# A change to a kernel

A Trainium2 kernel in raw Bass. Each change is traced through the code before it is run; then its result is given, and at the end why.

## The inputs

From the reference program:

~~~python
D_MODEL = 1024
BATCH = 1
SEQ = 256
DEPTH = 2
DEC_BATCH = 8
DEC_SEQ = 8
PAST_LEN = 2048
PAGE_SIZE = 128
N_A_LAYERS = DEPTH // 2
N_B_LAYERS = DEPTH - N_A_LAYERS
SSM_EXPAND = 2
D_INNER = SSM_EXPAND * D_MODEL
SSM_HEAD_DIM = 64
SSM_HEADS = D_INNER // SSM_HEAD_DIM
SSM_GROUPS = 8
SSM_HEADS_PER_GROUP = SSM_HEADS // SSM_GROUPS
D_STATE = 128
CONV_W = 4
CONV_DIM = D_INNER + 2 * SSM_GROUPS * D_STATE
IN_PROJ_DIM = D_INNER + CONV_DIM + SSM_HEADS
SSD_CHUNK = 128
HEAD_DIM = 64
DIL_PATTERNS = ((128, 1), (512, 4), (2048, 16))
N_DIL = len(DIL_PATTERNS)
HEADS_PER_BRANCH = D_MODEL // (2 * HEAD_DIM)
KV_PER_BRANCH = 2
Q_PER_KV = HEADS_PER_BRANCH // KV_PER_BRANCH
N_Q_HEADS = N_DIL * HEADS_PER_BRANCH
N_KV_HEADS = N_DIL * KV_PER_BRANCH
ATTN_OUT_DIM = HEADS_PER_BRANCH * HEAD_DIM
WIN_MAX = max(w for w, _ in DIL_PATTERNS)
WIN_BUF = min(WIN_MAX, PAST_LEN)
ROPE_DIM = HEAD_DIM // 4
ROPE_THETA = 500000.0
Q_BLOCK = 128
PEER_HEADS = 8
PEER_N_KEYS = 128
~~~

The reference program's inputs, by name, type and shape:

~~~text
x_prompt: float32 [1, 256, 1024]
x_sample: float32 [8, 8, 1024]
state_conv: float32 [1, 8, 3, 4096]
state_ssm: float32 [1, 8, 32, 64, 128]
cache_k: float32 [8, 2048, 6, 64]
cache_v: float32 [8, 2048, 6, 64]
p_prompt: float32 [2, 1, 256, 256]
p_sample: float32 [2, 8, 8, 256]
norm_mix: float32 [2, 1024]
norm_ffn: float32 [2, 1024]
norm_ple: float32 [2, 1024]
ssm_w_in: float32 [1, 1024, 6176]
ssm_conv_w: float32 [1, 4, 4096]
ssm_conv_b: float32 [1, 4096]
ssm_dt_bias: float32 [1, 32]
ssm_a_log: float32 [1, 32]
ssm_d: float32 [1, 32]
ssm_norm: float32 [1, 2048]
ssm_w_out: float32 [1, 2048, 1024]
kv_norm: float32 [1024]
w_kv: float32 [1024, 768]
k_norm: float32 [64]
w_q: float32 [1, 1024, 1536]
q_norm: float32 [1, 64]
w_o: float32 [1, 512, 1024]
peer_w_query: float32 [2, 1024, 2048]
peer_sub_keys: float32 [2, 2, 128, 128]
peer_u: float32 [2, 16384, 1024]
peer_v: float32 [2, 16384, 1024]
ple_w_proj: float32 [2, 256, 1024]
ple_w_gate: float32 [2, 1024, 1024]
~~~

## The kernel

This version passes the check below. Parts that the changes do not touch are left out, as marked.

~~~python
import numpy as np
import concourse.bass as bass
import concourse.mybir as mybir
from concourse.alu_op_type import AluOpType as ALU
from contextlib import ExitStack
ACT = mybir.ActivationFunctionType
AX = mybir.AxisListType
F32 = mybir.dt.float32
U32 = mybir.dt.uint32
I32 = mybir.dt.int32
D = 1024
KD = D // 128
NTOK = 320
ROWS = (128, 128, 64)
OFF = (0, 128, 256)
GROUP_TILES = {"P": (0, 1), "S": (2,)}
ALL = (0, 1, 2)
DEC_B, DEC_T, PAST = 8, 8, 2048
D_INNER, CONV_DIM, HEADS, GROUPS, HG, HP, NS = 2048, 4096, 32, 8, 4, 64, 128
# ... lines 20 to 29 left out
C_ID, C_TRI, C_STRICT, C_TRIS, C_STRICTS, C_ONES, C_BM, C_ID2, C_IOTA, C_END = 0, 128, 256, 384, 448, 512, 640, 648, 712, 728
def shape_constants():
# ... lines 32 to 36 left out
    k, s = k[:64], s[:, :64]
    same = k // DEC_T == s // DEC_T
    c[:64, C_TRIS:C_TRIS + 64] = (k <= s) & same
# ... lines 40 to 45 stand in the diff
DILATION = (1, 4, 16)
WINDOW = (128, 512, 2048)
NQH, NKH = 24, 6
# ... lines 49 to 51 left out
def attention_masks():
    q = np.arange(128)[:, None]
    parts = []
# ... lines 55 to 77 left out
    return np.stack([np.cos(ang), np.sin(ang)], axis=2).transpose(1, 0, 2, 3).reshape(128, 48).astype(np.float32)
class Signal:
    def __init__(self, sem, counts):
        self.sem, self.n, self.counts = sem, 0, counts
    def mark(self, key=None, by=1):
        self.n += by
        if key is not None:
            self.counts[key] = self.n
        return self.sem, by
    def at(self, key):
        return self.sem, self.counts[key]
# ... lines 89 to 94 left out
def build(nc, I, O, counts):
# ... lines 96 to 98 left out
    with ctx:
        sb = lambda name, shape, dt=F32: ctx.enter_context(nc.sbuf_tensor(name, shape, dt))
        signals = {}
        def signal(name):
            if name not in signals:
                if name not in counts:
                    counts[name] = AnyCount()
                signals[name] = Signal(ctx.enter_context(nc.semaphore(name)), counts[name])
            return signals[name]
        cst = sb("cst", [128, C_END])
        h = sb("h", [128, 3, D])
        u = sb("u", [128, 3, D])
        uT = sb("uT", [128, 16, NTOK])
# ... lines 112 to 117 left out
        ones = cst[:, C_ONES:C_ONES + 128]
        def area(base, *shape):
            n = int(np.prod(shape))
            v = arena[:, base:base + n]
            if len(shape) == 2:
                v = v.rearrange("p (a b) -> p a b", a=shape[0])
            if len(shape) == 3:
                v = v.rearrange("p (a b c) -> p a b c", a=shape[0], b=shape[1])
            return v
# ... lines 127 to 141 left out
        def full_at(key):
            b, n = jobs.get(key, (0, 1))
            return bank_full[b].sem, n
        def filled(eng, key):
            eng.wait_ge(*full_at(key))
            return banks[:, jobs.get(key, (0, 1))[0], :]
# ... lines 148 to 152 left out
        def advance(steps, n=None):
            for _ in steps if n is None else range(n):
                if n is not None:
                    next(steps, None)
# ... lines 157 to 159 left out
        def plan_weight(key, matrix, row0, col0, cols, rows=512):
# ... lines 161 to 197 left out
        def load_weights(sp, upto):
            while load_sent[0] < upto:
                i = load_sent[0]
                if i >= NW:
                    sp.wait_ge(*full_at(last_user[i - NW]))
                sp.dma_start(slot_view(i), loads[i][0]).then_inc(*w_ready[i % NW].mark(by=16))
# ... lines 204 to 206 left out
        dt, da, dtmp, dtmp2, dtmp3 = (small[:, 104 + 96 * i:200 + 96 * i].rearrange("p (t g) -> p t g", t=3) for i in range(5))
        a_bc = small[:, 584:616]
        dtb_bc = small[:, 616:648]
        d_bc = small[:, 648:680]
        ex = small[:, 680:968].rearrange("p (t g) -> p t g", t=3)
# ... lines 212 to 215 left out
        xs = [area(11264, D_INNER), area(11264 + D_INNER, D_INNER), area(29440, D_INNER)]
        btok = area(17408, 3, 1024)
        T0 = 20480
# ... lines 219 to 223 left out
        w_dt = area(T0 + 6768, 8, 32)
# ... lines 225 to 228 left out
        seg_l = area(T0, 2, 4, 128)
        dec = area(T0 + 1024, 2, 512)
        xdt = area(T0 + 2048, 2, 256)
        xdtt = area(T0 + 2560, 2, 256)
# ... lines 233 to 244 stand in the diff
        BLOCKS = (128, 128, 64)
        PSLOTS = 14
        LEAD = 6
# ... lines 248 to 368 left out
        h_in = [signal(f"h_loaded{t}") for t in range(3)]
        gain_in = [signal(f"gain_loaded{i}") for i in range(2)]
        cst_in = signal("constants_loaded")
# ... lines 372 to 378 stand in the diff
        squares = signal("squares_summed")
        u_ready = signal("u_normalised")
        sk_in = signal("sub_keys_loaded")
        prow_in = signal("ple_rows_loaded")
        gathered = [signal(f"rows_gathered{k}") for k in range(PSLOTS)]
# ... lines 384 to 394 left out
        act_done, dve_done, pool_done = signal("scalar_result"), signal("vector_result"), signal("pool_result")
        def stepper(eng, order):
            def s(ins, sig=None, key=None):
                sig = sig or order
                ins.then_inc(*sig.mark(key))
                eng.wait_ge(sig.sem, sig.n)
            def freeing(ins, key):
                ins.then_inc(*free(key))
                eng.wait_ge(*freed(key))
            return s, freeing
        def step_of(t, g):
            return t * GROUPS + g
        def tri_of(t):
# ... lines 408 to 413 stand in the diff
            return ap.unsqueeze(1).to_broadcast([ap.shape[0], n, ap.shape[1]])
        def heads(ap):
            return ap.rearrange("p (h d) -> p h d", d=64)
# ... lines 417 to 434 left out
        def _(pe):
            def transposes(key, pieces):
                bank = claim(pe, key)
                for col, src in pieces:
                    r, c = src.shape[0], src.shape[-1]
                    mm = pe.transpose(bank[0:c, col:col + r], src, ident[0:r, 0:r])
                mm.then_inc(*full(key))
# ... lines 442 to 448 left out
            def norm_taken(key, tiles=ALL):
                for t in tiles:
                    for half in range(2):
                        pe.wait_ge(*freed(("uT", key, t, half)))
# ... lines 453 to 455 left out
            def project_block(key, n, kchunks, tiles=ALL):
                acc = {t: claim(pe, (key, n, t)) for t in tiles}
# ... lines 458 to 469 left out
            pe.wait_ge(*cst_in.at("cst"))
            norm_transposes("mix0")
            pe.wait_ge(dtw_in.sem, 16)
# ... lines 473 to 480 stand in the diff
            for half in range(2):
                transposes(("rows", half), [(j * 29, conv_rows[:, (16 * half + j) * 128:(16 * half + j + 1) * 128])
# ... lines 483 to 492 left out
            for n in range(8):
                w = [weight(pe, ("xbc", n, half), ("xbc", 4 * n + 3)) for half in range(2)]
                for j in range(4):
                    acc = claim(pe, ("xbc", 4 * n + j))
# ... lines 497 to 502 left out
            for q in range(8):
                for j in range(4):
                    pe.wait_ge(*pool_done.at(("newrow", 4 * q + j)))
                transposes(("newst", q), [(j * 128, newT[:, 4 * q + j, :]) for j in range(4)])
# ... lines 507 to 515 stand in the diff
                for i in range(2):
# ... lines 517 to 533 stand in the diff
                tok = slice(OFF[t], OFF[t] + R)
                pe.wait_ge(*dve_done.at(("seg", t, g)))
                bank = claim(pe, ("seg", t, g))
# ... lines 537 to 545 left out
            def scan_back(t, g):
                R, x = ROWS[t], step_of(t, g) % 2
                if t == 1:
                    pe.wait_ge(*freed(("state", 0, g)))
                    bank = claim(pe, ("inter", t, g))
                    pe.matmul(bank[:, 0:256], bcT[:, 8 + g, OFF[t]:OFF[t] + R], hT[:, g, :], start=True, stop=True)\
                      .then_inc(*full(("inter", t, g)))
                pe.wait_ge(*dve_done.at(("m", t, g)))
                pe.wait_ge(*pool_done.at(("xdt", t, g)))
# ... lines 555 to 597 left out
            def first_scores(q):
                for b in range(4 * q, 4 * q + 4):
                    pe.wait_ge(*freed(("q", b)))
                scores(0, 0, [q])
            def after_sample_turn(g):
# ... lines 603 to 607 left out
                    project_block("out", g, 16, (0,))
                if g == 2:
                    pe.wait_ge(*freed(("sk", 0)))
                    norm_transposes("ffn0", (0,))
                if 2 <= g < 6:
                    first_queries(g - 2)
                if 3 <= g < 7:
                    first_scores(g - 3)
            for q in range(6):
                for t in range(3):
                    pe.wait_ge(*freed(("tok", q, t)))
            pe.wait_ge(*dve_done.at("da"))
            pe.wait_ge(*dve_done.at(("silu", CONV_BLKS - 1)))
# ... lines 621 to 629 stand in the diff
                rows, k = slice(64 * (hd % 2), 64 * (hd % 2) + 64), hd // 2
                mm = pe.matmul(bank[rows, k * 8:(k + 1) * 8], da[0:64, 2, hd:hd + 1].to_broadcast([64, 64]),
                               cst[0:64, C_BM:C_BM + 8], start=True, stop=True)
            mm.then_inc(*full("ec"))
            scan_front(0, 0)
            for n in range(3 * GROUPS):
                if n >= 2 * GROUPS:
                    sample_turn(n - 2 * GROUPS)
                if n + 1 < 3 * GROUPS:
                    scan_front(*divmod(n + 1, GROUPS))
                scan_back(*divmod(n, GROUPS))
                if n % GROUPS == 0 and n > 0:
                    turn_rows(n // GROUPS - 1)
                if n >= 2 * GROUPS:
                    after_sample_turn(n - 2 * GROUPS)
            turn_rows(2)
            def turn_indices(l, t):
                pe.wait_ge(*dve_done.at(("expert", l, t, HPT[t] // 2 - 1)))
                transposes(("idx", l, t), [(0, pick1[:, 0:HPT[t] * TOPK])])
            def finish_select(l, t):
                turn_indices(l, t)
                yield
# ... lines 652 to 748 left out
            def prompt_scores(t, hd):
                r, j = divmod(hd, 4)
                rows, K = slice(64 * r, 64 * r + 64), 128 * (t + 1)
# ... lines 752 to 797 left out
            def sample_scores(p):
                for c in range(7):
                    pe.wait_ge(*freed(("kc", p, c)))
                for c in range(4):
                    bank = claim(pe, ("ss", p, c))
                    for b2 in range(2):
                        rows, q = slice(64 * b2, 64 * b2 + 64), qst[:, :, 2 * p + b2, :]
# ... lines 805 to 819 left out
            def sample_values(p):
# ... lines 821 to 826 left out
                for b2 in range(2):
                    rows = slice(64 * b2, 64 * b2 + 64)
# ... lines 829 to 926 left out
            def late():
# ... lines 928 to 930 left out
                for n in range(2):
                    acc = {t: claim(pe, ("late_out", n, t)) for t in (1, 2)}
# ... lines 933 to 1021 left out
        def _(sp):
            def load_gain(i, name, row, last=None):
                if last is not None:
                    sp.wait_ge(*u_ready.at(last))
                sp.dma_start(gain[:, i, :], row.to_broadcast([128, D])).then_inc(*gain_in[i].mark(name, 16))
            for t in range(3):
                src = I["x_prompt"][0, OFF[t]:OFF[t] + 128, :] if t < 2 else I["x_sample"].rearrange("b s d -> (b s) d")
                sp.dma_start(h[0:ROWS[t], t, :], src).then_inc(*h_in[t].mark("x", 16))
            load_gain(0, "mix0", I["norm_mix"][0:1, :])
            sp.dma_start(cst[:, :], I["constants"]).then_inc(*cst_in.mark("cst", 16))
            sp.dma_start(w_dt, I["w_in"][:, DT_COL:DT_COL + 32].rearrange("(k p) n -> p k n", p=128)).then_inc(dtw_in.sem, 16)
# ... lines 1033 to 1040 left out
            sp.dma_start(dtb_bc, I["ssm_dt_bias"].to_broadcast([128, 32])).then_inc(vec_in.sem, 16)
            sp.dma_start(d_bc, I["ssm_d"].to_broadcast([128, 32])).then_inc(vec_in.sem, 16)
            sp.dma_start(sk_raw, I["peer_sub_keys"][0].rearrange("c k d -> k c d")).then_inc(*sk_in.mark(0, 16))
            load_gain(FFN_SLOT, "ffn0", I["norm_ffn"][0:1, :])
            load_weights(sp, load_index[("out", 0, 0)])
            for q in range(8):
                sp.wait_ge(*freed(("newst", q)))
                cols = slice(q * 512, (q + 1) * 512)
                sp.dma_start(O["prompt_conv"][0, 0, :, cols], newst[0:3, q, :]).then_inc(*newst_out.mark(by=16))
                sp.dma_start(O["sample_conv"][0, :, :, cols].rearrange("b w c -> (b w) c"), newst[3:27, q, :])\
                  .then_inc(*newst_out.mark("all", 16))
            load_weights(sp, load_index[("out", 1, 0)])
            def store_state(blk):
                sp.wait_ge(*dve_done.at(("hnew", blk)))
                sp.dma_start(O["sample_ssm"][0, :, 2 * blk:2 * blk + 2, :, :].rearrange("b h p n -> (h p) b n"),
                             hnew[:, blk % 2, :, :]).then_inc(*hnew_out[blk % 2].mark(blk, 16))
            for t in range(3):
# ... lines 1058 to 1084 stand in the diff
            def store_tokens(t):
                sp.wait_ge(*dve_done.at(("ple", 1, 1, t)))
                if t < 2:
                    sp.dma_start(O["y_prompt"][0, OFF[t]:OFF[t] + 128, :], h[:, t, :]).then_inc(stored.sem, 16)
# ... lines 1089 to 1096 left out
            for n in range(2):
                sp.wait_ge(*full_at(("late_out", n, 2)))
            sp.dma_start(masks[:, 0:768], I["masks"][:, 384:1152]).then_inc(*masks_in.mark("P", 16))
            sp.dma_start(masks[:, 768:1152], I["masks"][:, 0:384]).then_inc(*masks_in.mark("P", 16))
            def load_ple_rows(l, t, last=None):
                src = I["p_prompt"][l, 0, OFF[t]:OFF[t] + 128, :] if t < 2 else I["p_sample"][l].rearrange("b s d -> (b s) d")
                if last is not None:
                    sp.wait_ge(*full_at(("pT",) + last))
                sp.dma_start(p_rows[0:ROWS[t], :], src).then_inc(*prow_in.mark((l, t), 16))
            def store_heads(t):
                sp.wait_ge(*dve_done.at(("rope", t)))
                for name, src in (("k", qkn[:, NQH:, :].rearrange("p h d -> p (h d)")), ("v", kvs[:, t, 384:768])):
                    dst = O["prompt_" + name][0, OFF[t]:OFF[t] + 128] if t < 2 else O["sample_" + name].rearrange("b s h d -> (b s) h d")
                    sp.dma_start(dst.rearrange("t h d -> t (h d)"), src[0:ROWS[t], :]).then_inc(*stored.mark(("heads", t), 16))
            def load_cache(p, w, halves=(0, 1)):
                name, ready = ("cache_k", "cache_v")[w], (keys_in[p % 2], values_in)[w]
                for b2 in halves:
                    rows = I[name][2 * p + b2]
                    dst = key_halves[p % 2][b2] if w == 0 else cache[:, 1, 13 * b2:13 * b2 + 13, :]
                    last = key_block(p, 13 * b2 + 12) if w == 0 else dst[:, 12, :]
                    cut = lambda r, g: r[:, :, 2 * g:2 * g + 2, :].rearrange("b m h d -> m b (h d)")
                    sp.dma_start(dst[:, 0:4, :], cut(rows[PAST - 512:, :, :].rearrange("(b m) h d -> b m h d", m=128), 1))\
                      .then_inc(*ready.mark(by=16))
                    sp.dma_start(dst[:, 4:12, :], cut(rows.rearrange("(m b) h d -> b m h d", b=16)[0:8], 2))\
                      .then_inc(*ready.mark(by=16))
                    sp.dma_start(last, rows[PAST - 128:, 0:2, :].rearrange("m h d -> m (h d)")).then_inc(*ready.mark(p, by=16))
# ... lines 1123 to 1166 left out
            sp.dma_start(proj_w, I["ple_w_proj"][1].rearrange("(k p) n -> p k n", p=128)).then_inc(*last_ple_in.mark(by=16))
            for half in range(2):
                sp.dma_start(gate_w[:, 4 * half:4 * half + 4, :],
                             I["ple_w_gate"][1, half * 512:(half + 1) * 512, :].rearrange("(k p) n -> p k n", p=128))\
                  .then_inc(*last_ple_in.mark("all", 16))
# ... lines 1172 to 1182 left out
        def _(act):
# ... lines 1184 to 1206 left out
            for n in range(4):
# ... lines 1208 to 1211 left out
                if n == 0:
# ... lines 1213 to 1217 left out
                    freeing(act.activation(ngT, bank[:, 0:16], ACT.Copy), "ng")
            def conv_tanh(b):
                act.wait_ge(*dve_done.at(("conv", b)))
                s(act.activation(sg[:, b % 3, :], cacc[:, b % 3, :], ACT.Tanh, scale=0.5), act_done, ("ctanh", b))
# ... lines 1222 to 1229 stand in the diff
                s(act.activation(raw[:, b % 4, 3:259], bank[:, 0:256], ACT.Copy))
                freeing(act.activation(raw[:, b % 4, 259:347].rearrange("p (b w) -> p b w", b=8)[:, :, 3:11],
                                       bank[:, 256:320].rearrange("p (b w) -> p b w", b=8), ACT.Copy), ("xbc", b))
# ... lines 1233 to 1237 left out
            for q in range(8):
                bank = filled(act, ("newst", q))
                freeing(act.activation(newst[0:27, q, :], bank[0:27, :], ACT.Copy), ("newst", q))
# ... lines 1241 to 1247 stand in the diff
                (t, g), x = divmod(n, GROUPS), n % 2
                R = ROWS[t]
                if n >= 2:
                    act.wait_ge(*full_at(("y", (n - 2) // 8, (n - 2) % 8)))
                bank = filled(act, ("seg", t, g))
                freeing(act.activation(dec[0:R, x, 0:4 * R], bank[0:R, 0:4 * R], ACT.Exp), ("seg", t, g))
            def take_score(l, t, q):
                bank = filled(act, ("score", l, t, q))
                if q >= 2 and l == 0:
                    act.wait_ge(*dve_done.at(("gate_in", l, t, q - 2)))
                elif q >= 2:
                    if t > 0:
                        act.wait_ge(*dve_done.at(("gate_in", 1, t - 1, q)))
                elif (l, t) != (0, 0):
                    l0, t0 = UNITS[3 * l + t - 1]
                    act.wait_ge(*dve_done.at(("gate_in", l0, t0, HPT[t0] // 2 - 1)))
                freeing(act.activation(score_rows(l, q), bank.rearrange("p (j r) -> p j r", j=4), ACT.Copy), ("score", l, t, q))
# ... lines 1265 to 1267 left out
            def after_sample_turn(g):
# ... lines 1269 to 1272 left out
                if g == 2:
                    take_turned("ffn0", 0)
                if 2 <= g < 6:
                    for b in range(4 * g - 8, 4 * g - 4):
                        bank = filled(act, ("q", b))
                        freeing(act.activation(qT[:, b, 0:128], bank[:, 0:128], ACT.Copy), ("q", b))
                if 3 <= g < 7:
                    take_score(0, 0, g - 3)
            decay_exp(0)
            for n in range(3 * GROUPS):
                (t, g), x = divmod(n, GROUPS), n % 2
                R = ROWS[t]
                if t == 2:
                    for i in range(2):
                        for q in range(2):
                            bank = filled(act, ("h0T", 2 * g + i, q))
                            if g >= 1:
                                act.wait_ge(*full_at(("inter", 2, g - 1)))
# ... lines 1291 to 1295 left out
                if GROUPS < n <= 2 * GROUPS:
# ... lines 1297 to 1300 left out
                    freeing(act.activation(hfin[:, gf % 2, :], bank[:, 0:256], ACT.Copy), ("hfin", gf))
                if t == 2:
                    after_sample_turn(g)
                act.wait_ge(*dve_done.at(("gated", t, g)))
                s(act.activation(yt[0:R, x, :], z[0:R, t, g * 256:(g + 1) * 256], ACT.Square,
                                 accum_out=gvar[0:R, t, g:g + 1]), act_done, ("gsq", t, g))
            def finish_select(l, t):
                x, n = (3 * l + t) % 2, HPT[t] * TOPK
                act.wait_ge(*dve_done.at(("gate_in", l, t, HPT[t] // 2 - 1)))
                s(act.activation(pgate[:, x, 0:n], pgate[:, x, 0:n], ACT.Exp), act_done, ("gate_exp", l, t))
                yield
# ... lines 1312 to 1329 left out
            def ask_rows():
                for i in range(19):
                    if i in (2, 4, 6, 8):
# ... lines 1333 to 1335 left out
                        if m == 3:
                            act.wait_ge(*full_at(("q1", 2, 0)))
# ... lines 1338 to 1460 left out
            def chain(t):
# ... lines 1462 to 1486 left out
                for g in range(4):
                    bank = filled(act, ("qk", t, g)).rearrange("p (j r) -> p j r", j=4)
                    if g == 3:
                        dst = kT[:, :, OFF[t]:OFF[t] + R] if t < 2 else kTs
# ... lines 1491 to 1493 left out
                    else:
                        if g == 0:
                            act.wait_ge(*dve_done.at("qst_zero"))
                        for r in range(2):
                            rows = slice(64 * r, 64 * r + 64)
                            dst = qst[rows, g, :, 32 * r:32 * r + 32].rearrange("p b (j i) -> p b j i", j=4)
                            src = bank[rows, :, 0:64].rearrange("p j (b i) -> p b j i", i=8)
                            for j in range(4):
                                ins = act.activation(dst[:, :, j, :], src[:, :, j, :], ACT.Copy)
# ... lines 1503 to 1601 left out
        def _(dve):
            s, freeing = stepper(dve, dve_order)
            def tell(key):
                s(dve.tensor_copy(small[:, 1200:1201], cst[:, 0:1]), dve_done, key)
# ... lines 1606 to 1623 left out
                                               ALU.mult, ALU.mult), u_ready, (key, t))
            s(dve.memset(small[:, :], 0.0), dve_done, "small")
            norm("mix0", 0)
# ... lines 1627 to 1633 stand in the diff
            s(dve.tensor_scalar(da, dtmp3, 0.0, None, ALU.is_equal))
            s(dve.tensor_tensor(dtmp3, dtmp3, da, ALU.add))
            s(dve.tensor_tensor(dtmp2, dtmp2, da, ALU.add))
# ... lines 1637 to 1640 left out
            s(dve.scalar_tensor_tensor(da, dt, -1.0, repeat(a_bc, 3), ALU.mult, ALU.mult), dve_done, "da")
# ... lines 1642 to 1662 left out
            def silu(b):
# ... lines 1664 to 1666 left out
                if 8 <= b < 16:
                    for t in range(3):
                        dve.wait_ge(*full_at(("tok", b // 4 - 2, t)))
                dst = xc[:, b % 8, :] if b < 16 else bcT[:, b - 16, :]
# ... lines 1671 to 1676 left out
            def decays(n):
                t, g = divmod(n, GROUPS)
                R, x = ROWS[t], n % 2
                if n >= 2:
                    dve.wait_ge(*full_at(("seg", (n - 2) // 8, (n - 2) % 8)))
                s(dve.tensor_tensor(seg_l[0:R, x, :, 0:R], repeat(strict_of(t), 4), spread(da[0:R, t, 4 * g:4 * g + 4], R),
                                    ALU.mult), dve_done, ("seg", t, g))
            for q in range(8):
                dve.wait_ge(*full_at(("newst", q)))
# ... lines 1686 to 1709 left out
            def add_to_h(key, l, t, n):
                hh = h[0:ROWS[t], t, n * 512:(n + 1) * 512]
# ... lines 1712 to 1715 left out
            def top16(*jobs):
                ends = [0] * len(jobs)
                def step(j, ins):
                    ins.then_inc(*dve_order.mark())
# ... lines 1720 to 1734 left out
            def pick_quad(l, t, q):
                x, n = (3 * l + t) % 2, 2 * TOPK
                ks = slice(n * q, n * q + n)
                dve.wait_ge(*freed(("score", l, t, q)))
                for c in (0, 2):
                    top16(*((score_rows(l, q)[:, i, :], top_v[:, i, :], top_i[:, i, :]) for i in (c, c + 1)))
                    yield
                pair = top_v.rearrange("p (h c) k -> p h c k", c=2)
                grid = cand.rearrange("p h (a b) -> p h a b", a=TOPK)
                s(dve.tensor_tensor(grid, pair[:, :, 0, :].unsqueeze(3).to_broadcast([128, 2, TOPK, TOPK]),
                                    pair[:, :, 1, :].unsqueeze(2).to_broadcast([128, 2, TOPK, TOPK]), ALU.add))
                top16(*((cand[:, i, :], best_v[:, i, :], best_j[:, i, :]) for i in range(2)))
                yield
                s(dve.tensor_copy(top_f, top_i))
                for shift, dst in ((True, best_a), (False, best_b)):
                    j32 = ptmp.bitcast(U32)[:, 0:n].rearrange("p (h k) -> p h k", h=2)
                    s(dve.tensor_scalar(j32, best_j, 4 if shift else 15, None, ALU.logical_shift_right if shift else ALU.bitwise_and))
                    s(dve.tensor_copy(dst, j32))
                keys = top_f.rearrange("p (h c) k -> p h c k", c=2)
                if q == 0 and (l, t) != (0, 0):
                    dve.wait_ge(*full_at(("idx",) + UNITS[3 * l + t - 1]))
                for c, (pos, dst) in enumerate(((best_a, pick1[:, ks]), (best_b, pick2))):
                    s(dve.tensor_tensor(onehot, pos.rearrange("p h k -> p (h k)").unsqueeze(2).to_broadcast([128, n, 16]),
                                        cst[:, C_IOTA:C_IOTA + 16].unsqueeze(1).to_broadcast([128, n, 16]), ALU.is_equal))
                    hot4 = onehot.rearrange("p (h k) a -> p h k a", h=2)
                    s(dve.tensor_tensor(hot4, hot4, keys[:, :, c, :].unsqueeze(2).to_broadcast([128, 2, TOPK, 16]), ALU.mult))
                    s(dve.tensor_reduce(dst, onehot, AX.X, ALU.add))
                    if c == 0:
                        yield
                s(dve.scalar_tensor_tensor(pick1[:, ks], pick1[:, ks], float(PK), pick2, ALU.mult, ALU.add))
                s(dve.tensor_scalar(expert[:, x, ks], pick1[:, ks], float(l * EXPERTS), None, ALU.add), dve_done, ("expert", l, t, q))
                g = pgate[:, x, ks].rearrange("p (h k) -> p h k", h=2)
                s(dve.tensor_tensor(g, best_v, best_v[:, :, 0:1].to_broadcast([128, 2, TOPK]), ALU.subtract),
                  dve_done, ("gate_in", l, t, q))
                yield
            def after_sample_turn(g):
                if g < 2:
# ... lines 1772 to 1779 stand in the diff
            for n in range(3 * GROUPS):
                t, g = divmod(n, GROUPS)
                R, x = ROWS[t], n % 2
                if n + 2 < 3 * GROUPS:
# ... lines 1784 to 1806 stand in the diff
                dve.wait_ge(*pool_done.at(("dxs", t, g)))
                if t == 0:
                    bank = filled(dve, ("y", t, g))
# ... lines 1810 to 1822 stand in the diff
                if t == 1:
                    s(dve.tensor_tensor(heads(hT[:, g, :]), heads(hT[:, g, :]), spread(ex[:, t, 64 + 4 * g:68 + 4 * g], 64), ALU.mult))
                    bank = filled(dve, ("state", t, g))
# ... lines 1826 to 1914 left out
            def embed(l, t):
# ... lines 1916 to 1918 left out
                for n in range(2):
# ... lines 1920 to 1925 left out
                    hh = h[0:R, t, n * 512:(n + 1) * 512]
                    s(dve.tensor_tensor(hh, hh, gt, ALU.add), dve_done, ("ple", l, n, t))
                yield
            def normalise_heads(t):
# ... lines 1930 to 1936 left out
                for g in range(3):
                    src = q_raw[0:R, g * 512:(g + 1) * 512].rearrange("p (r j d) -> p r j d", r=2, j=4)
                    dst = qkn[0:R, 8 * g:8 * g + 8, :].rearrange("p (j r) d -> p r j d", r=2)
# ... lines 1940 to 2011 left out
            def sample_back(p):
                bank = filled(dve, ("soT", p))[:, 0:128].rearrange("p (b r c f i) -> p b r c f i", b=2, r=2, c=2, f=2)
                for r in range(2):
                    for f in range(2):
                        for c in range(2):
                            src = bank[64 * r:64 * r + 64, :, r, c, f, :]
                            dst = uT[64 * f:64 * f + 64, 2 * r + c, 256 + 16 * p:272 + 16 * p].rearrange("p (b i) -> p b i", b=2)
                            ins = dve.tensor_copy(dst, src)
# ... lines 2020 to 2100 left out
            for ph in range(7):
# ... lines 2102 to 2104 left out
                else:
                    dve.wait_ge(*gain_in[PLE_SLOT].at("ple10"))
                    for n in range(2):
                        rows = slice(64 * n, 64 * n + 64)
# ... lines 2109 to 2132 left out
        def _(pool):
# ... lines 2134 to 2136 left out
            for half in range(2):
                pool.wait_ge(*freed(("rows", half)))
            for b in range(CONV_BLKS):
# ... lines 2140 to 2144 left out
                s(pool.tensor_copy(newT[:, b, 0:3], raw[:, b % 4, 256:259]))
                s(pool.tensor_copy(newT[:, b, 3:27].rearrange("p (b w) -> p b w", b=8), q[:, :, 8:11]), pool_done, ("newrow", b))
            pool.wait_ge(*dve_done.at("scan_area"))
# ... lines 2148 to 2154 stand in the diff
                    tp, gp = divmod(n - 2, GROUPS)
                    pool.wait_ge(*full_at(("y", tp, gp)))
                    pool.wait_ge(*full_at(("state", tp, gp) if tp < 2 else ("hupd", 2 * gp + 1, 1)))
# ... lines 2158 to 2164 left out
                if t == 2:
                    if g >= 2:
                        pool.wait_ge(*full_at(("inter", 2, g - 2)))
                    c = ctm[:, g % 2, :, :]
                    diag = bass.AP(c.tensor, c.offset, [list(c.ap[0]), [72, 8], [1, 8]])
                    s(pool.tensor_copy(diag, bcT[:, 8 + g, 256:320].rearrange("p (b w) -> p b w", b=8)), pool_done, ("ctm", g))
                    pool.wait_ge(*freed("ec"))
                    for i in range(2):
# ... lines 2173 to 2179 stand in the diff
                pool.wait_ge(*hfin_out[g % 2].at(g))
            for blk in (14, 15):
                pool.wait_ge(*hnew_out[blk % 2].at(blk))
            pool.wait_ge(*dve_done.at("scan_over"))
            for ph in range(7):
                for kind, n, at in phase_blocks(ph):
                    (l, t), (k, use) = UNITS[n], turn_of[kind, n, at]
                    if kind == "u":
                        if at % (2 * TOPK) == 0:
                            pool.wait_ge(*dve_done.at(("expert", l, t, at // (2 * TOPK))))
                        rows = expert[:, n % 2, at:at + 1]
                    else:
                        if at == 0:
                            pool.wait_ge(*dve_done.at(("rowsel", l, t)))
                        rows = rowsel[:, n % 3, token(t, at):token(t, at) + 1]
# ... lines 2195 to 2207 left out
def kernel(**inputs):
# ... lines 2209 to 2214 left out
    def program(counts):
        nc = bacc.Bacc("TRN2", target_bir_lowering=False, num_devices=1, dynamic_dma_scratch_size=8192)
        I = {n: nc.dram_tensor(n, a.shape, F32, kind="ExternalInput").ap() for n, a in arrays.items()}
        O = {n: nc.dram_tensor("out_" + n, shape, F32, kind="ExternalOutput").ap() for n, shape in OUTPUTS}
# ... lines 2219 to 2224 left out
~~~

## The check

Each version is built for the chip and then run in the instruction-level simulator with its race detector on. The run must end, and the outputs must be finite and agree with the reference within bounds. A version can fail by a data race, a semaphore race, a deadlock, NaN or inf, wrong values, a read of memory that it has not written, or a refusal by the build. The simulator fills memory that was never written with NaN and refuses most reads of bytes that still belong to an earlier tile.

## Change 1, to the kernel above

~~~diff
--- before.py
+++ after.py
@@ -40,6 +40,7 @@
     c[:64, C_STRICTS:C_STRICTS + 64] = (k > s) & same
     c[:, C_ONES:C_ONES + 128] = 1.0
     c[:64, C_BM:C_BM + 8] = k // DEC_T == np.arange(8)[None, :]
+    c[64:, C_BM:C_BM + 4] = k // DEC_T == 4 + np.arange(4)[None, :]
     c[:, C_ID2:C_ID2 + 64] = np.arange(128)[:, None] % 64 == np.arange(64)[None, :]
     c[:, C_IOTA:C_IOTA + 16] = np.arange(16)[None, :]
     return c
@@ -233,12 +234,12 @@
         hT = area(T0 + 3072, 8, 256)
         yt = area(T0 + 5120, 2, 256)
         ctm = area(T0 + 5632, 2, 8, 64)
-        bm = area(T0 + 6656, 8, 128)
+        bm = area(T0 + 6656, 2, 4, 128)
         hfin = area(T0 + 7680, 2, 256)
         dxs = area(T0 + 8192, 2, 256)
         cbm = area(T0 + 8704, 2, 128)
         assert T0 + 8960 <= ARENA
-        h0 = [v.rearrange("p (b n) -> p b n", b=8) for v in (u[:, 2, :], btok[:, 0, :], btok[:, 1, :])]
+        h0 = [v.rearrange("p (b n) -> p b n", b=8) for v in (u[:, 2, :], u[:, 1, :], btok[:, 0, :], btok[:, 1, :])]
         h0T = bcT[:, :, 0:128].rearrange("p (s b) n -> p s b n", s=2)
         hnew = hT.rearrange("p g n -> p (g n)").rearrange("p (s b n) -> p s b n", s=2, b=8)
         UNITS = ((0, 0), (0, 1), (0, 2), (1, 0), (1, 1), (1, 2))
@@ -372,7 +373,7 @@
         rows_in = signal("conv_rows_loaded")
         dtw_in = signal("dt_weights_loaded")
         vec_in = signal("head_vectors_loaded")
-        h0_in = [signal(f"state_loaded{i}") for i in range(3)]
+        h0_in = [signal(f"state_loaded{i}") for i in range(4)]
         hnew_out = [signal(f"state_stored{i}") for i in range(2)]
         hfin_out = [signal(f"final_state_stored{i}") for i in range(2)]
         newst_out = signal("conv_rows_stored")
@@ -408,6 +409,8 @@
             return cst[:, C_TRI:C_TRI + 128] if t < 2 else cst[0:64, C_TRIS:C_TRIS + 64]
         def strict_of(t):
             return cst[:, C_STRICT:C_STRICT + 128] if t < 2 else cst[0:64, C_STRICTS:C_STRICTS + 64]
+        def parts(t):
+            return (slice(0, 128),) if t < 2 else (slice(0, 64), slice(64, 128))
         def spread(ap, n):
             return ap.unsqueeze(2).to_broadcast([ap.shape[0], ap.shape[1], n])
         def repeat(ap, n):
@@ -473,8 +476,9 @@
             for t in range(3):
                 acc = claim(pe, ("dt", t))
                 for k in range(KD):
-                    mm = pe.matmul(acc[0:ROWS[t], 0:32], uT[:, k, OFF[t]:OFF[t] + ROWS[t]], w_dt[:, k, :],
-                                   start=(k == 0), stop=(k == KD - 1))
+                    for rows in parts(t):
+                        mm = pe.matmul(acc[rows, 0:32], uT[:, k, OFF[t]:OFF[t] + ROWS[t]], w_dt[:, k, :],
+                                       start=(k == 0), stop=(k == KD - 1))
                 mm.then_inc(*full(("dt", t)))
             project_block("z", 0, KD)
             pe.wait_ge(rows_in.sem, 64)
@@ -507,9 +511,9 @@
             def sample_turn(g):
                 for i in range(2):
                     blk = 2 * g + i
-                    pe.wait_ge(*h0_in[blk % 3].at(blk))
+                    pe.wait_ge(*h0_in[blk % 4].at(blk))
                     for q in range(2):
-                        transposes(("h0T", blk, q), [(b * 128, h0[blk % 3][:, 4 * q + b, :]) for b in range(4)])
+                        transposes(("h0T", blk, q), [(b * 128, h0[blk % 4][:, 4 * q + b, :]) for b in range(4)])
             def sample_states(g):
                 x = step_of(2, g) % 2
                 pe.wait_ge(*pool_done.at(("ctm", g)))
@@ -517,17 +521,18 @@
                     for q in range(2):
                         pe.wait_ge(*freed(("h0T", 2 * g + i, q)))
                 bank = claim(pe, ("inter", 2, g))
-                for i in range(2):
-                    for b in range(8):
-                        mm = pe.matmul(bank[0:64, i * 128:(i + 1) * 128], ctm[:, g % 2, b, :], h0T[:, i, b, :],
+                for b in range(8):
+                    for i in range(2):
+                        mm = pe.matmul(bank[64 * i:64 * i + 64, 0:128], ctm[:, g % 2, b, :], h0T[:, i, b, :],
                                        start=(b == 0), stop=(b == 7))
                 mm.then_inc(*full(("inter", 2, g)))
                 pe.wait_ge(*dve_done.at(("bm", g)))
                 for i in range(2):
                     for q in range(2):
+                        rows = slice(64 * q, 64 * q + 64)
                         bank = claim(pe, ("hupd", 2 * g + i, q))
-                        mm = pe.matmul(bank[:, :], xdtt[0:64, x, i * 128:(i + 1) * 128],
-                                       bm[0:64, 4 * q:4 * q + 4, :], start=True, stop=True)
+                        mm = pe.matmul(bank[:, :], xdtt[rows, x, i * 128:(i + 1) * 128],
+                                       bm[rows, g % 2, :, :], start=True, stop=True)
                         mm.then_inc(*full(("hupd", 2 * g + i, q)))
             def scan_front(t, g):
                 R, x = ROWS[t], step_of(t, g) % 2
@@ -621,9 +626,10 @@
             for t in range(3):
                 R = ROWS[t]
                 bank = claim(pe, ("cum", t))
-                pe.matmul(bank[0:R, 0:32], tri_of(t), da[0:R, t, :], start=True, stop=True)
-                pe.matmul(bank[0:R, 32:64], strict_of(t), da[0:R, t, :], start=True, stop=True)
-                pe.matmul(bank[0:R, 64:96], ones[0:R, 0:R], da[0:R, t, :], start=True, stop=True)\
+                for rows in parts(t):
+                    pe.matmul(bank[rows, 0:32], tri_of(t), da[0:R, t, :], start=True, stop=True)
+                    pe.matmul(bank[rows, 32:64], strict_of(t), da[0:R, t, :], start=True, stop=True)
+                pe.matmul(bank[:, 64:96], ones[0:R, :], da[0:R, t, :], start=True, stop=True)\
                   .then_inc(*full(("cum", t)))
             bank = claim(pe, "ec")
             for hd in range(HEADS):
@@ -1058,27 +1064,28 @@
                 for half in range(2):
                     sp.wait_ge(*full_at(("uT", "mix0", t, half)))
             def load_state(blk):
-                if blk >= 3:
-                    sp.wait_ge(*dve_done.at(("hnew", blk - 3)))
-                sp.dma_start(h0[blk % 3],
+                if blk >= 4:
+                    sp.wait_ge(*dve_done.at(("hnew", blk - 4)))
+                sp.dma_start(h0[blk % 4],
                              I["state_ssm"][0, :, 2 * blk:2 * blk + 2, :, :].rearrange("b h p n -> (h p) b n"))\
-                  .then_inc(*h0_in[blk % 3].mark(blk, 16))
+                  .then_inc(*h0_in[blk % 4].mark(blk, 16))
             def store_final(g):
                 sp.wait_ge(*freed(("hfin", g)))
                 sp.dma_start(O["prompt_ssm"][0, 0, 4 * g:4 * g + 4, :, :].rearrange("(i h) p n -> (h p) i n", i=2),
                              hfin[:, g % 2, :].rearrange("p (i n) -> p i n", i=2)).then_inc(*hfin_out[g % 2].mark(g, 16))
             load_state(0)
+            load_state(1)
             for g in range(6):
                 store_final(g)
             sp.wait_ge(*full_at(("state", 1, 7)))
-            load_state(1)
             load_state(2)
+            load_state(3)
             for g in (6, 7):
                 store_final(g)
             for g in range(8):
                 for blk in (2 * g, 2 * g + 1):
-                    if blk + 3 < 16:
-                        load_state(blk + 3)
+                    if blk + 4 < 16:
+                        load_state(blk + 4)
                     store_state(blk)
                 if g < 6:
                     load_weights(sp, load_index[("out", 0, 0)] + (8, 10, 14, 16, 18, 20)[g])
@@ -1222,8 +1229,10 @@
             def take_tokens(n):
                 for t in range(3):
                     bank = filled(act, ("tok", n, t))
-                    dst = xs[t][0:ROWS[t], n * 512:(n + 1) * 512] if n < 4 else btok[0:ROWS[t], t, (n - 4) * 512:(n - 3) * 512]
-                    freeing(act.activation(dst, bank[0:ROWS[t], :], ACT.Copy), ("tok", n, t))
+                    dst = xs[t][:, n * 512:(n + 1) * 512] if n < 4 else btok[:, t, (n - 4) * 512:(n - 3) * 512]
+                    if t == 2:
+                        s(act.activation(dst[64:128, :], bank[0:64, :], ACT.Copy))
+                    freeing(act.activation(dst[0:ROWS[t], :], bank[0:ROWS[t], :], ACT.Copy), ("tok", n, t))
             for b in range(CONV_BLKS):
                 bank = filled(act, ("xbc", b))
                 act.wait_ge(*pool_done.at(("rawstate", b)))
@@ -1241,7 +1250,7 @@
             for t in range(3):
                 R = ROWS[t]
                 bank = filled(act, ("cum", t))
-                freeing(act.activation(ex[0:R, t, :], bank[0:R, 0:96], ACT.Exp), ("cum", t))
+                freeing(act.activation(ex[:, t, :], bank[:, 0:96], ACT.Exp), ("cum", t))
             bank = filled(act, "ec")
             freeing(act.activation(ec, bank[:, 0:128].rearrange("p (k b) -> p k b", k=16), ACT.Exp), "ec")
             def decay_exp(n):
@@ -1627,7 +1636,7 @@
             dve.wait_ge(vec_in.sem, 48)
             for t in range(3):
                 bank = filled(dve, ("dt", t))
-                freeing(dve.tensor_tensor(dt[0:ROWS[t], t, :], bank[0:ROWS[t], 0:32], dtb_bc[0:ROWS[t], :], ALU.add), ("dt", t))
+                freeing(dve.tensor_tensor(dt[:, t, :], bank[:, 0:32], dtb_bc, ALU.add), ("dt", t))
             s(dve.scalar_tensor_tensor(dtmp, dt, -1.0, dt, ALU.mult, ALU.max), dve_done, "dt_abs")
             dve.wait_ge(*act_done.at("dt_ln"))
             s(dve.tensor_scalar(dtmp3, dtmp, 1.0, -1.0, ALU.add, ALU.add))
@@ -1772,8 +1781,30 @@
                     add_to_h("out", 0, 0, g)
                 if g == 1:
                     norm("ffn0", FFN_SLOT, (0,))
-                if g in (4, 5):
-                    advance(pick_quad(0, 0, g - 4))
+                if g >= 4:
+                    advance(early_picks, (3, 3, 2, 2)[g - 4])
+            def block_rows(g):
+                if g >= 2:
+                    dve.wait_ge(*full_at(("hupd", 2 * g - 3, 1)))
+                s(dve.tensor_tensor(bm[:, g % 2, :, :], repeat(btok[:, 2, g * 128:(g + 1) * 128], 4),
+                                    spread(cst[:, C_BM:C_BM + 4], 128), ALU.mult), dve_done, ("bm", g))
+            def new_states(g):
+                for i in range(2):
+                    blk = 2 * g + i
+                    dve.wait_ge(*pool_done.at(("h0s", blk)))
+                    if blk == 0:
+                        dve.wait_ge(*full_at(("hfin", 7)))
+                    if blk >= 2:
+                        dve.wait_ge(*hnew_out[blk % 2].at(blk - 2))
+                    for q in range(2):
+                        bank = filled(dve, ("hupd", blk, q))
+                        freeing(dve.tensor_tensor(hnew[:, i, 4 * q:4 * q + 4, :], h0[blk % 4][:, 4 * q:4 * q + 4, :],
+                                                  bank.rearrange("p (b n) -> p b n", b=4), ALU.add), ("hupd", blk, q))
+                    tell(("hnew", blk))
+            def first_picks():
+                for q in range(2):
+                    yield from pick_quad(0, 0, q)
+            early_picks = first_picks()
             decays(0)
             decays(1)
             mix(0)
@@ -1784,23 +1815,10 @@
                     decays(n + 2)
                 if n + 1 < 3 * GROUPS:
                     mix(n + 1)
-                if t == 2:
-                    if g >= 1:
-                        dve.wait_ge(*full_at(("hupd", 2 * g - 1, 1)))
-                    s(dve.tensor_tensor(bm[0:64, :, :], repeat(btok[0:64, 2, g * 128:(g + 1) * 128], 8),
-                                        spread(cst[0:64, C_BM:C_BM + 8], 128), ALU.mult), dve_done, ("bm", g))
-                    for i in range(2):
-                        blk = 2 * g + i
-                        dve.wait_ge(*pool_done.at(("h0s", blk)))
-                        if blk == 0:
-                            dve.wait_ge(*full_at(("hfin", 7)))
-                        if blk >= 2:
-                            dve.wait_ge(*hnew_out[blk % 2].at(blk - 2))
-                        for q in range(2):
-                            bank = filled(dve, ("hupd", blk, q))
-                            freeing(dve.tensor_tensor(hnew[:, i, 4 * q:4 * q + 4, :], h0[blk % 3][:, 4 * q:4 * q + 4, :],
-                                                      bank.rearrange("p (b n) -> p b n", b=4), ALU.add), ("hupd", blk, q))
-                        tell(("hnew", blk))
+                if n == 2 * GROUPS - 1:
+                    block_rows(0)
+                if t == 2 and g + 1 < GROUPS:
+                    block_rows(g + 1)
                 y = yt[0:R, x, :]
                 if n >= 2:
                     dve.wait_ge(*act_done.at(("gsq", (n - 2) // 8, (n - 2) % 8)))
@@ -1810,13 +1828,24 @@
                     freeing(dve.tensor_tensor(y, bank[0:R, 0:256], dxs[0:R, x, :], ALU.add), ("y", t, g))
                 else:
                     bank = filled(dve, ("inter", t, g))
-                    freeing(dve.tensor_tensor(heads(y), heads(bank[0:R, 0:256]), spread(ex[0:R, t, 4 * g:4 * g + 4], 64),
-                                              ALU.mult), ("inter", t, g))
+                    if t == 1:
+                        freeing(dve.tensor_tensor(heads(y), heads(bank[:, 0:256]), spread(ex[:, t, 4 * g:4 * g + 4], 64),
+                                                  ALU.mult), ("inter", t, g))
+                    else:
+                        for i in range(2):
+                            ins = dve.tensor_tensor(heads(y[:, 128 * i:128 * i + 128]), heads(bank[64 * i:64 * i + 64, 0:128]),
+                                                    spread(ex[0:64, 2, 4 * g + 2 * i:4 * g + 2 * i + 2], 64), ALU.mult)
+                            if i == 0:
+                                s(ins)
+                            else:
+                                freeing(ins, ("inter", t, g))
                     s(dve.tensor_tensor(y, y, dxs[0:R, x, :], ALU.add))
                     bank = filled(dve, ("y", t, g))
                     freeing(dve.tensor_tensor(y, y, bank[0:R, 0:256], ALU.add), ("y", t, g))
                 zz = z[0:R, t, g * 256:(g + 1) * 256]
                 s(dve.tensor_tensor(zz, zz, y, ALU.mult), dve_done, ("gated", t, g))
+                if t == 2:
+                    new_states(g)
                 if t == 0:
                     bank = filled(dve, ("state", t, g))
                     freeing(dve.tensor_copy(hT[:, g, :], bank[:, 0:256]), ("state", t, g))
@@ -2148,7 +2177,7 @@
             pool.wait_ge(vec_in.sem, 48)
             for n in range(3 * GROUPS):
                 t, g = divmod(n, GROUPS)
-                R, x = ROWS[t], n % 2
+                R, x = 128, n % 2
                 pool.wait_ge(*freed(("cum", t)))
                 pool.wait_ge(*freed(("tok", g // 2, t)))
                 if n >= 2:
@@ -2173,7 +2202,7 @@
                         blk = 2 * g + i
                         for q in range(2):
                             pool.wait_ge(*full_at(("h0T", blk, q)))
-                        hh = h0[blk % 3]
+                        hh = h0[blk % 4]
                         s(pool.tensor_tensor(hh, hh, spread(ec[:, blk, :], 128), ALU.mult), pool_done, ("h0s", blk))
             tables = {which: I["peer_" + which].rearrange("l e d -> (l e) d") for which in "uv"}
             for g in (6, 7):
~~~

### Trace

1. The hunks, in order.
- `c[64:, C_BM:C_BM + 4]`: fills rows 64..127 of four columns of `cst`.
- `bm` becomes `area(T0 + 6656, 2, 4, 128)`. `h0` gains a fourth slot, `u[:, 1, :]`.
- `h0_in`: four semaphores.
- `parts(t)`: row halves for the sample tile.
- PE `dt`: sample product written twice, to rows 0..63 and 64..127.
- PE `sample_turn`: `blk % 4`. `sample_states`: `inter` for t=2 is stacked on rows 64*i. `hupd` contracts over rows 64*q.
- PE `cum`: both halves for t=2, ones product on 128 rows.
- SP: `load_state` on four slots, two issued early.
- ACT `take_tokens`: second copy to rows 64..127. `ex` exponential on 128 rows.
- DVE `dt` add on 128 rows.
- DVE: `early_picks` with 3, 3, 2, 2 steps; `block_rows`, `new_states`; loop body reordered; `inter` read in two halves for t=2.
- Pool: `R = 128`; `hh = h0[blk % 4]`.

2. Constants. `k` is already cut to 64 rows, so row 64+k gets 1 in column j where k // 8 == 4+j. `block_rows` multiplies `repeat(btok[:, 2, ...], 4)` by `cst[:, C_BM:C_BM + 4]`: rows 0..63 select batches 0..3, rows 64..127 batches 4..7. `hupd` q=1 uses rows 64..127 of both operands. The `ec` product still reads rows 0..63 and eight columns, unchanged. The arithmetic holds.

3. Size of `bm`: 2*4*128 = 1024 columns, as 8*128 was. It ends at T0+7680, where `hfin` starts. It covers `w_dt` (T0+6768 to T0+7024); the `dt` banks were filled and taken by DVE long before `block_rows(0)` at n=15. Closed.

4. Are rows 64..127 written before Pool reads them with R=128? `btok[:, 2]` and `xs[2]` get them from `s(act.activation(dst[64:128, :], bank[0:64, :], ACT.Copy))`, for `xs[2]` ahead of the `tok` free that Pool waits on. `dt` rows come from the doubled matmul, and `ex` rows from `cum`, which writes columns 0..63 in both halves and 64..95 on all rows. Closed for these three.

5. PSUM groups. Within bank `dt` for t=2 the two open accumulation groups lie on partitions 0..63 and 64..127. The Trainium skill's page on PSUM says the zero region is bank × the 32-partition quadrants written, so neither start clears the other's bits. The same holds for `inter` rows 0 and 64. The `hupd` halves read different row tiles but each claims its own key, hence its own accumulation. `heads(bank[64:128, 0:128])` is a PSUM input next to an SBUF `ex[0:64]`, so the two-SBUF-input quadrant rule does not touch it.

6. State slots. blk 0 goes to `u[:, 2]`, blk 1 to `u[:, 1]`, after the waits on `full_at(("uT", "mix0", t, half))`. blk 2 and 3 go to `btok[:, 0]` and `btok[:, 1]` after `full_at(("state", 1, 7))`. blk 4 waits for `hnew` 0, and blk 15 for `hnew` 11. Printed writers of `u` in the turns: `norm("ffn0", FFN_SLOT, (0,))` concerns tile 0. Any scratch use in left-out lines cannot be judged. PE at g=2 needs blk 4, which needs `hnew` 0, made by DVE at g=0: no cycle.

7. `bm` double buffer. `block_rows(g)` for g=2 waits for `hupd` (1, 1), the last reader of slot 0 (g=0). For g=7 it waits for `hupd` (11, 1), g=5, slot 1. Both are the right readers. `hupd` banks are now freed after `y`. The bank map is left out.

8. The step counts. Every `yield` of `pick_quad` is printed: two in the loop over `c in (0, 2)`, one after the `cand` top16, one at `c == 0` in the one-hot loop, one after `gate_in`. That is five per quad, ten for `first_picks`. `advance(early_picks, (3, 3, 2, 2)[g - 4])` calls `next` that many times:
- g=4: steps 1..3 (quad 0).
- g=5: steps 4..6; `gate_in` (0,0,0) is issued in step 5, and step 6 starts quad 1.
- g=6: steps 7, 8.
- g=7: steps 9, 10; `gate_in` (0,0,1) is issued in step 10.
The sum is right. Does anyone need `gate_in` earlier than g=7?

9. ACT needs it. `if 3 <= g < 7: take_score(0, 0, g - 3)` and, inside, `if q >= 2 and l == 0: act.wait_ge(*dve_done.at(("gate_in", l, t, q - 2)))`. At g=5, q=2: wait for `gate_in` (0,0,0). DVE issues it in `after_sample_turn(5)`. Before that DVE passes n=21: `mix(22)`, then `inter` (2,5), `y` (2,5), `gated`, `new_states(5)`. The h0T copies of g=5 stand earlier in ACT's trip than `after_sample_turn(5)`. `gsq` for n=19 is also behind it. The place of `decay_exp(22)` is left out; if it precedes `after_sample_turn`, this wait is met.

10. At g=6, q=3: ACT waits in trip n=22 for `gate_in` (0,0,1). By step 8 that is issued only in DVE's `after_sample_turn(7)`. Where does DVE call it? The loop body is printed from its head through the `gated` line, `new_states(g)` and the `state` branches, with no such call, so in trip n=23 it follows `bank = filled(dve, ("inter", t, g))` for (2,7).

11. Can `inter` (2,7) fill while ACT stands in trip 22? PE's `sample_states(7)` first does `pe.wait_ge(*freed(("h0T", 2 * g + i, q)))` for blocks 14 and 15. Those banks are taken by `bank = filled(act, ("h0T", 2 * g + i, q))` at the top of ACT's trip n=23, after `after_sample_turn(6)` of trip 22. ACT also cannot run ahead there, since it is one queue and the wait is blocking.

12. The cycle: ACT (trip 22) waits for `gate_in` (0,0,1) → DVE (trip 23) waits for `inter` (2,7) → PE waits for `h0T` 14 freed → ACT trip 23. Could another increment of `dve_done` reach the count? The key's count is the value at that very mark, and DVE is the one that raises it in program order, so earlier marks cannot reach it. Before the change `if g in (4, 5): advance(pick_quad(0, 0, g - 4))` issued `gate_in` (0,0,1) at g=5, ahead of ACT's g=6 wait, so the old schedule had no such cycle.

13. Does anything fail before that? Steps 2 to 7 found no illegal operand, no unwritten row and no unordered access in printed lines. Left-out uses of `u[:, 1]` remain unknown. The cycle does not depend on timing: it holds on every schedule. Forecast: the machine stops in the last sample turns, with ACT, DVE and PE waiting on one another.

Verdict before the run: it deadlocks (chance of passing: 3 in 100).

### Result

The version deadlocked.

~~~text
DeadlockException: Deadlock detected!
simulate(): machine quiescent with 9 timeline(s) still parked — deadlock:
  Core 0: DVE waits for PE, PE waits for ACT, ACT waits for DVE.
  Core 0: DVE is stuck at I-10739 (TensorTensor, kernel.py:1836): bank_full2 (Sem102) is 36 and must be >= 37. PE I-1986 (Matmult, kernel.py:526) would add 1, but comes 17 instructions after I-1969, where PE is stuck; 80 more instructions would add to it.
  Core 0: PE is stuck at I-1969 (EventSemaphore, just before kernel.py:526): bank_free5 (Sem113) is 35 and must be >= 36. ACT I-7719 (Activation, kernel.py:1300) would add 1, but comes 4 instructions after I-7712, where ACT is stuck; 1 more instruction would add to it.
  Core 0: ACT is stuck at I-7712 (Activation, kernel.py:1273): vector_result (Sem184) is 166 and must be >= 172. DVE I-10748 (TensorTensor, kernel.py:1846) would add 1, but comes 5 instructions after I-10739, where DVE is stuck; 124 more instructions would add to it.
  Core 0: SP is stuck at I-6555 (DMACopy, kernel.py:1061): vector_result (Sem184) is 166 and must be >= 168. DVE I-10748 (TensorTensor, kernel.py:1846) would add 1, but comes 5 instructions after I-10739, where DVE is stuck; 124 more instructions would add to it.
  Core 0: PL is stuck at I-15821 (EventSemaphore, just before kernel.py:2226): state_stored0 (Sem
~~~

## Trying a fix

Steps 10 to 12 name this cycle: ACT at `vector_result` 166 of 172, PE at `bank_free5` 35 of 36, DVE at `bank_full2` 36 of 37. The repair must issue `gate_in` (0,0,1) by DVE's `after_sample_turn(6)`, so all ten steps belong to turns 4 to 6.

~~~diff
--- before.py
+++ after.py
@@ -1782,6 +1782,6 @@
                 if g == 1:
                     norm("ffn0", FFN_SLOT, (0,))
-                if g >= 4:
-                    advance(early_picks, (3, 3, 2, 2)[g - 4])
+                if 4 <= g < 7:
+                    advance(early_picks, (3, 3, 4)[g - 4])
             def block_rows(g):
                 if g >= 2:
~~~

Steps 7 to 10 now run in turn 6, before DVE waits for `inter` (2,7), a wait it reached while ACT stood still. Quad 1 needs only the score copied at g=4, so no new cycle arises, and `gate_in` (0,0,0) stays in turn 5. The count is again ten. What remains is a second fault after the old stop: later uses of `u[:, 1, :]` or of the upper rows stand in left-out lines. Chance of passing: 88 in 100.

The patched version passed the check.

The run confirms that finishing quad 1 in turn 6 removes the ring and that no second fault showed behind it; the patched version was not run on a chip. The patch cures the fault and adds no wait. The "must" before the run holds only while ACT's wait for `gate_in` (0,0,1) stays in its turn 6. It gives up the spread into g=7: turn 6 carries four steps and turn 7 none. `(3, 4, 3)` would also put step 5 by turn 5 and step 10 by turn 6; no run tested it.

## Why change 1 failed

The rule comes from the code and the message: each engine issues in order, and a wait blocks everything behind it on that queue. Previously `if g in (4, 5): advance(pick_quad(0, 0, g - 4))` finished quad 1 at g=5, before ACT's request at g=6. On a chip (not run) these waits could not be met either; the Trainium skill's page on debugging hangs lists unsatisfiable waits as a cause of hangs.

The trace in hindsight. The forecast before the run was right. Steps 8 and 10 to 12 decided it, and they hold. The message cannot name the keys; that PE's stuck wait is on `h0T` rather than a bank claim is likely. Of the six marks from 166 to 172 the printed lines give five (`gated`, two `hnew`, `expert`, `gate_in`); the sixth likely lies in left-out lines. Step 10 infers the place of DVE's call of `after_sample_turn` from the printed part of the loop body; the call itself is left out, and the count on which ACT stands fits that place. Steps 6, 7 and 9 rested partly on left-out lines: uses of `u[:, 1]`, the bank map, the place of `decay_exp`. The patched version keeps all three as they were and passes, so those doubts close for the simulator.

To carry over. When work on one engine is spread over later loop trips, find each wait on a mark that now comes later and check that the waiting engine does not still owe, behind that wait, what the work ahead of the mark needs, directly or through another engine.
